# A change to a kernel

A Trainium2 kernel in Tile. Each change is traced through the code before it is run; then its result is given, and at the end why.

## The inputs

From the reference program:

~~~python
D_MODEL = 1024
BATCH = 1
SEQ = 512
DEPTH = 2
N_A = DEPTH // 2
N_B = DEPTH - N_A
DIFF_HEADS = 8
DIFF_HEAD_DIM = 64
DIFF_V_DIM = 2 * DIFF_HEAD_DIM
DIFF_QK_WIDTH = DIFF_HEADS * 2 * DIFF_HEAD_DIM
DIFF_V_WIDTH = DIFF_HEADS * DIFF_V_DIM
MLA_HEADS = 8
MLA_NOPE = 128
MLA_ROPE = 64
MLA_V = 128
Q_LORA = 384
KV_LORA = 256
D_FF = 4 * D_MODEL
ROPE_THETA = 10000.0
EPS = 1e-6
SUBLN_EPS = 1e-5
Q_BLOCK = 128
kernel_name = "yoco_diffattn_mla_hybrid"
_drawn_inputs = setup_inputs
def setup_inputs(seed: int = 0) -> dict:
    key = jax.random.key(seed)
    ks = jax.random.split(key, 24)
    return {
        "x": jax.random.normal(ks[0], (BATCH, SEQ, D_MODEL), jnp.float32),
        "attn_norm_g": _g(ks[1], (DEPTH, D_MODEL)),
        "w_qkv_a": _w(ks[2], (N_A, D_MODEL, 2 * DIFF_QK_WIDTH + DIFF_V_WIDTH), D_MODEL),
        "lambda_q1": 0.1 * jax.random.normal(ks[3], (N_A, DIFF_HEAD_DIM), jnp.float32),
        "lambda_k1": 0.1 * jax.random.normal(ks[4], (N_A, DIFF_HEAD_DIM), jnp.float32),
        "lambda_q2": 0.1 * jax.random.normal(ks[5], (N_A, DIFF_HEAD_DIM), jnp.float32),
        "lambda_k2": 0.1 * jax.random.normal(ks[6], (N_A, DIFF_HEAD_DIM), jnp.float32),
        "subln_g": _g(ks[7], (N_A, DIFF_V_DIM)),
        "w_o_a": _w(ks[8], (N_A, DIFF_V_WIDTH, D_MODEL), DIFF_V_WIDTH),
        "kv_in_norm_g": _g(ks[9], (D_MODEL,)),
        "w_dkv": _w(ks[10], (D_MODEL, KV_LORA + MLA_ROPE), D_MODEL),
        "kv_norm_g": _g(ks[11], (KV_LORA,)),
        "w_ukv": _w(ks[12], (KV_LORA, MLA_HEADS * (MLA_NOPE + MLA_V)), KV_LORA),
        "w_dq": _w(ks[13], (N_B, D_MODEL, Q_LORA), D_MODEL),
        "q_norm_g": _g(ks[14], (N_B, Q_LORA)),
        "w_uq": _w(ks[15], (N_B, Q_LORA, MLA_HEADS * (MLA_NOPE + MLA_ROPE)), Q_LORA),
        "w_o_b": _w(ks[16], (N_B, MLA_HEADS * MLA_V, D_MODEL), MLA_HEADS * MLA_V),
        "mlp_norm_g": _g(ks[17], (DEPTH, D_MODEL)),
        "w_up": _w(ks[18], (DEPTH, D_MODEL, D_FF), D_MODEL),
        "w_down": _w(ks[19], (DEPTH, D_FF, D_MODEL), D_FF),
        "final_norm_g": _g(ks[20], (D_MODEL,)),
    }
def setup_inputs(seed=0):
    import zlib
    import numpy as np
    out = dict(_drawn_inputs(seed))
    spreads = {}
    factors = {'lambda_q1': 2.863,
     'lambda_q2': 8.0,
     'subln_g': 3.788,
     'kv_in_norm_g': 8.0,
     'kv_norm_g': 8.0,
     'q_norm_g': 8.0,
     'mlp_norm_g': 2.678,
     'final_norm_g': 2.941}
    for name, (base, spread) in spreads.items():
        noise = np.random.default_rng([zlib.crc32(name.encode()), seed]).standard_normal(out[name].shape)
        drawn = base * np.exp(spread * noise) if base else spread * noise
        out[name] = __import__('jax').numpy.asarray(drawn.astype(out[name].dtype))
    for name, factor in factors.items():
        out[name] = (out[name] * factor).astype(out[name].dtype)
    return out
~~~

## The kernel

This version passes the check below.

~~~python
import math
from contextlib import ExitStack
import numpy as np
import concourse.bass as bass
import concourse.tile as tile
from concourse import mybir
from concourse._compat import with_exitstack
F32 = mybir.dt.float32
F32R = mybir.dt.float32r
AF = mybir.ActivationFunctionType
ALU = mybir.AluOpType
P = 128
T = 512
NT = T // P
D = 1024
KD = D // P
DFF = 4096
NH = 8
HD = 64
EPS = 1e-6
SUBLN_EPS = 1e-5
LAMBDA_INIT = 0.8 - 0.6 * math.exp(-0.3 * 0)
SCALE_A = HD ** -0.5
SCALE_B = (128 + 64) ** -0.5
MASKED = -1e30
G_ATTN_A, G_ATTN_B, G_MLP_A, G_MLP_B, G_KVIN, G_KV, G_Q, G_SUB = 0, 8, 16, 24, 32, 40, 42, 45
G_ROWS = 46
class Weights:
    RAW, DEPTH = 4, 3
    def __init__(self, nc, pool, size):
        self.nc, self.pool, self.size = nc, pool, size
        self.specs, self.raws, self.parts = [], [], []
        self.taken = 0
        self.eng = nc.vector
    def add(self, name, shape, loads, cols=None, outs=None, eng=None):
        self.specs.append((name, shape, loads, cols, outs, eng or self.eng))
        return len(self.specs) - 1
    def tile(self, dt, name, tag, shape, bufs):
        n = shape[1] * shape[2]
        assert n <= self.size, (name, shape)
        t = self.pool.tile([P, self.size], dt, name=name, tag=tag, bufs=bufs)
        return t[:, :n].rearrange("p (a b) -> p a b", b=shape[2])
    def load(self, upto):
        while len(self.raws) < min(upto, len(self.specs)):
            name, shape, loads, *_ = self.specs[len(self.raws)]
            raw = self.tile(F32, name + "r", "raw", shape, self.RAW)
            for to, src in loads:
                self.nc.sync.dma_start(raw[to], src)
            self.raws.append(raw)
    def prep(self, upto):
        while len(self.parts) < min(upto, len(self.specs)):
            n = len(self.parts)
            self.load(n + 1)
            name, shape, _, cols, outs, eng = self.specs[n]
            to = (P, shape[1], cols or shape[2])
            h = self.tile(F32R, name + "h", "wh", to, self.DEPTH)
            l = self.tile(F32R, name + "l", "wl", to, self.DEPTH)
            raw = self.raws[n]
            for d, v in outs or [(lambda t: t, lambda t: t)]:
                self.nc.scalar.copy(d(h), v(raw))
                eng.tensor_sub(d(l), v(raw), d(h).bitcast(F32))
            self.parts.append((h, l))
            self.raws[n] = None
            self.load(n + 1 + self.RAW)
    def get(self, n):
        assert n == self.taken, (n, self.taken, self.specs[n][0])
        self.taken += 1
        self.prep(n + 1)
        got, self.parts[n] = self.parts[n], None
        return got
    def ahead(self):
        self.prep(self.taken + 1)
class Filler:
    def __init__(self, jobs):
        self.gen = self.chain(jobs)
        self.left = sum(c for c, _ in jobs)
        self.debt = 0.0
    @staticmethod
    def chain(jobs):
        for _, job in jobs:
            yield from job()
    def pull(self, us):
        self.debt += us
        while self.debt > 0:
            c = next(self.gen, None)
            if c is None:
                self.left = self.debt = 0.0
                return
            self.debt -= c
            self.left -= c
    def drain(self):
        self.pull(1e9)
class Later:
    def __init__(self):
        self.now, self.count, self.due = 0.0, 0, []
    def add(self, us, fn):
        self.count += 1
        self.due.append((self.now + us, self.count, fn))
        self.due.sort(key=lambda d: d[:2])
    def spent(self, us):
        self.now += us
        while self.due and self.due[0][0] <= self.now:
            self.due.pop(0)[2]()
    def flush(self):
        while self.due:
            self.due.pop(0)[2]()
class Weave:
    def __init__(self):
        self.active = []
    def tick(self, share, fill):
        n = max(1, len(self.active))
        for t in list(self.active):
            if next(t, StopIteration) is StopIteration:
                self.active.remove(t)
            else:
                fill.pull(share / n)
        if not self.active:
            fill.pull(share)
    def run(self, tasks, per, fill, settle=0):
        ticks = len(tasks) * per
        n = 0
        while n < ticks or settle and self.active:
            if n % per == 0 and n < ticks:
                self.active.insert(0, tasks[n // per])
            self.tick(fill.left / max(1, ticks + settle - n), fill)
            n += 1
        fill.drain()
def side(jobs, task, every):
    fill = Filler(jobs)
    while next(task, StopIteration) is not StopIteration:
        fill.pull(every)
    fill.drain()
ALL = slice(None)
UNIT = 1152
PASS = 0.000422
SPACE = 0.7
ROPE_US = 6.5
PER, LAG_P, LAG_T, LAG_O, LAG_N = 2, 1, 2, 2, 1
SETTLE_A, SETTLE_B = 8, 4
OP_TAGS = ("acc", "s", "acc", "s", "acc")
@with_exitstack
def trunk(ctx: ExitStack, tc: tile.TileContext, io: dict, out: bass.AP):
    nc = tc.nc
    PSUM = bass.MemoryType.PSUM
    const = ctx.enter_context(tc.tile_pool(name="const", bufs=1))
    wp = ctx.enter_context(tc.tile_pool(name="wp", bufs=1))
    ap = ctx.enter_context(tc.tile_pool(name="ap", bufs=1))
    ps = ctx.enter_context(tc.tile_pool(name="ps", bufs=1, space=PSUM))
    NBIG = 46
    BANKS = {"acc": 3, "s": 2, "tr": 2, "o": 1}
    def big(name, dt=F32):
        return ap.tile([P, T], dt, name=name, tag="big", bufs=NBIG)
    def small(name, n=8):
        return ap.tile([P, n], F32, name=name, tag="small", bufs=48)
    def bank(name, tag):
        return ps.tile([P, T], F32, name=name, tag=tag, bufs=BANKS[tag])
    def xs_set(name):
        t = [[ap.tile([P, 4, T], F32R, name=f"{name}{n}{m}", tag="xs", bufs=4) for m in "hl"] for n in range(2)]
        return t, [tuple(t[c // 4][m][:, c % 4, :] for m in range(2)) for c in range(KD)]
    W = Weights(nc, wp, UNIT)
    later = Later()
    def w_view(w, c0, n, k0, nk):
        return w.rearrange("(k p) m -> p k m", p=P)[:, k0:k0 + nk, c0:c0 + n]
    def w_unit(w, c0, n, k0, nk, name, **kw):
        return W.add(name, (P, nk, n), [((ALL,), w_view(w, c0, n, k0, nk))], **kw)
    def w_units(w, c0, n, name, k0=0, nk=KD, step=4):
        return [(w_unit(w, c0, n, k, min(step, k0 + nk - k), f"{name}_{k}"), k - k0, min(step, k0 + nk - k))
                for k in range(k0, k0 + nk, step)]
    def rsqrt_cols(dst, ms, eps, scale=None):
        n = ms.shape[1]
        e = small("rs_e", n)
        if scale is None:
            nc.vector.tensor_scalar_add(e, ms, eps)
        else:
            nc.vector.tensor_scalar(e, ms, scale, eps, op0=ALU.mult, op1=ALU.add)
        nc.gpsimd.tensor_tensor(dst, e, mhalf.to_broadcast([P, n]), op=ALU.pow)
    def transposes(dst, src_of, n=NT):
        for i in range(n):
            nc.tensor.transpose(dst[:, i * P:(i + 1) * P], src_of(i), ident)
    def row_wide(cols, name):
        wide = big(name + "_w")
        nc.vector.tensor_copy(wide.rearrange("p (i q) -> p i q", q=P),
                              cols.unsqueeze(2).to_broadcast([P, NT, P]))
        return wide
    def row_ps(wide, name):
        dst = bank(name + "_ps", "tr")
        transposes(dst, lambda i: wide[:, i * P:(i + 1) * P])
        return dst
    def split_into(h, l, src, scale=None):
        if scale is None:
            nc.scalar.copy(h, src)
            nc.vector.tensor_sub(l, src, h.bitcast(F32))
        else:
            nc.scalar.activation(h, src, AF.Copy, scale=scale)
            nc.vector.scalar_tensor_tensor(l, src, scale, h.bitcast(F32), op0=ALU.mult, op1=ALU.subtract)
    def split(src, name, scale=None):
        h, l = big(name + "h", F32R), big(name + "l", F32R)
        split_into(h, l, src, scale)
        return h, l
    def mm3(dst, a, b, start, stop):
        (ah, al), (bh, bl) = a, b
        nc.tensor.matmul(dst, ah, bh, start=start, stop=False)
        nc.tensor.matmul(dst, ah, bl, start=False, stop=False)
        nc.tensor.matmul(dst, al, bh, start=False, stop=stop)
        us = 3 * PASS * max(256, dst.shape[-1])
        later.spent(us)
        return us
    def sub(pair, *idx):
        return tuple(t[idx] for t in pair)
    def square_sum(src, accum, first):
        if first:
            nc.scalar.activation(accum, src, AF.Square)
        else:
            sq = big("sq")
            nc.scalar.activation(sq, src, AF.Square)
            nc.gpsimd.tensor_add(accum, accum, sq)
    def col_sums(src, dst, name):
        pair = split(src, name)
        yield
        d = bank(name + "ps", "tr")
        for i in range(NT):
            cols = slice(i * P, (i + 1) * P)
            nc.tensor.matmul(d[:, 2 * i:2 * i + 2], pair[0][:, cols], ones, start=True, stop=False)
            nc.tensor.matmul(d[:, 2 * i:2 * i + 2], pair[1][:, cols], ones, start=False, stop=True)
        nc.vector.tensor_copy(dst, d[:, 0:2 * NT:2])
    def project(units, xs, name, done, n_m=2):
        nk = sum(n for _, _, n in units)
        def job():
            dsts = [bank(f"{name}_{m}", "acc") for m in range(n_m)]
            for u, k0, n in units:
                w = W.get(u)
                for m in range(n_m):
                    for k in range(n):
                        yield mm3(dsts[m], sub(w, ALL, k, slice(m * P, (m + 1) * P)), xs[k0 + k],
                                  k0 + k == 0, k0 + k == nk - 1)
                        if m == k == 0:
                            W.ahead()
                    if k0 + n == nk:
                        done(m, dsts[m])
        return nk * n_m * 3 * PASS * T, job
    def values(units, wsel, xs, nk, rcol, got, name):
        def job(ws=None):
            if ws is None:
                ws = [(W.get(u), k0, n) for u, k0, n in units]
            for pr in range(2):
                vh, vl = big(f"{name}vh{pr}", F32R), big(f"{name}vl{pr}", F32R)
                dst = bank(f"{name}vps{pr}", "acc")
                for ii in range(2):
                    tok = slice((2 * pr + ii) * P, (2 * pr + ii + 1) * P)
                    for w, k0, n in ws:
                        for k in range(n):
                            yield mm3(dst[:, ii * 256:(ii + 1) * 256], sub(xs[k0 + k], ALL, tok),
                                      wsel(w, k), k0 + k == 0, k0 + k == nk - 1)
                for ii in range(2):
                    def part(ii=ii, dst=dst, vh=vh, vl=vl, pr=pr):
                        cols = slice(ii * 256, (ii + 1) * 256)
                        split_into(vh[:, cols], vl[:, cols], dst[:, cols], rcol[:, 2 * pr + ii:2 * pr + ii + 1])
                    later.add(ii * SPACE, part)
                got.append((vh, vl))
            W.ahead()
        return nk * NT * 3 * PASS * 256, job
    def v_of(got):
        return lambda hh: lambda j: sub(got[j // 2], ALL, slice((j % 2) * 256 + hh * P, (j % 2) * 256 + (hh + 1) * P))
    def out_proj(w, heads, h0, n, finish, name, tags=("acc",)):
        step = 2
        units = [w_unit(w, m * P, step * P, h0, n, f"{name}w{h0}{m}") for m in range(0, KD, step)]
        def job():
            for at, u in enumerate(units):
                wu = W.get(u)
                for m in range(step):
                    c = step * at + m
                    dst = bank(f"{name}{h0}{c}", tags[c % len(tags)])
                    for k in range(n):
                        yield mm3(dst, sub(wu, ALL, k, slice(m * P, (m + 1) * P)), heads[h0 + k], k == 0, k == n - 1)
                        if m == k == 0:
                            W.ahead()
                    nc.vector.tensor_add(res[:, c, :], dst, res[:, c, :])
                    if finish is not None:
                        finish(c)
        return n * KD * 3 * PASS * T, job
    HALVES = (slice(0, HD), slice(HD, P))
    def stack_q(t, name):
        got = []
        for c in range(2):
            own, other = HALVES[c], HALVES[1 - c]
            s = big(f"{name}s{c}", F32R)
            nc.scalar.copy(s[own, :], t[own, :])
            nc.vector.tensor_sub(s[other, :], t[own, :], s[own, :].bitcast(F32))
            got.append(s)
        return got
    def stack_k(t, name):
        rest = big(f"{name}l", F32R)
        got = []
        for c in range(2):
            own, other = HALVES[c], HALVES[1 - c]
            s = big(f"{name}d{c}", F32R)
            nc.scalar.copy(s[own, :], t[own, :])
            nc.vector.tensor_sub(rest[own, :], t[own, :], s[own, :].bitcast(F32))
            nc.vector.tensor_copy(s[other, :], s[own, :])
            got.append(s)
        return got, rest
    def mm2(dst, q, k, rest, c, tok, n, start):
        own = HALVES[c]
        nc.tensor.matmul(dst, q[:, tok], k[:, :n], start=start, stop=False)
        nc.tensor.matmul(dst, q[own, tok], rest[own, :n], start=False, stop=True)
        later.spent(2 * PASS * max(256, n))
    def rope(src, tabs, got, name, parts=split):
        cosr, sinr = tabs
        t, sw = big(name + "t"), big(name + "sw")
        def swap(b):
            o = (b ^ 1) * 32
            nc.scalar.copy(sw[b * 32:(b + 1) * 32, :], src[o:o + 32, :])
        def turn():
            nc.gpsimd.tensor_mul(sw, sw, sinr)
            nc.gpsimd.tensor_add(t, t, sw)
        for b in range(4):
            later.add(b * SPACE, lambda b=b: swap(b))
        later.add(SPACE, lambda: nc.vector.tensor_mul(t, src, cosr))
        later.add(4 * SPACE, turn)
        later.add(ROPE_US, lambda: got.append(parts(t, name)))
    def tables(rb, name):
        cosr, sinr = big(name + "c"), big(name + "s")
        nc.vector.tensor_mul(cosr, cos0, rb)
        nc.vector.tensor_mul(sinr, sin0, rb)
        return cosr, sinr
    def wait(ticks):
        for _ in range(ticks):
            yield
    def softmax_parts(s, i, scale, total, name):
        n = P * (i + 1)
        st = small(name + "st", 1)
        sm = big(name + "sm")
        nc.vector.tensor_tensor_reduce(
            sm[:, :n], s[:, :n], mask[:, T - n:], -scale, 3e38, ALU.add, ALU.min, st)
        nc.scalar.activation(sm[:, :n], sm[:, :n], AF.Exp, bias=st, scale=-1.0, accum_out=total)
        return sm
    class Head:
        def __init__(self, name, at, quarter, hh):
            self.name, self.at, self.quarter, self.hh = name, at, quarter, hh
            self.o = self.a = None
    def attend(hd, a, i):
        name, gq, ii = hd.name, i // 2, i % 2
        if ii == 0:
            hd.a = [ap.tile([P, 4, 2 * P], F32R, name=f"{name}at{n}{gq}", tag=f"at{n}", bufs=2) for n in "hl"]
        ath, atl = hd.a
        tr = bank(f"{name}tr{i}", "tr")
        transposes(tr, lambda j: a[:, j * P:(j + 1) * P], i + 1)
        cols = (ALL, slice(0, i + 1), slice(ii * P, (ii + 1) * P))
        src = tr[:, :(i + 1) * P].rearrange("p (j q) -> p j q", q=P)
        nc.scalar.copy(ath[cols], src)
        nc.vector.tensor_sub(atl[cols], src, ath[cols].bitcast(F32))
        if ii == 0:
            return
        yield from wait(LAG_O)
        if gq == 0:
            hd.o = bank(name + "o", "o")
        vs = hd.quarter.vs(hd.hh)
        for j in range(i + 1):
            lo = P if j == i else 0
            mm3(hd.o[:, gq * 2 * P + lo:(gq + 1) * 2 * P], vs(j), (ath[:, j, lo:], atl[:, j, lo:]), j == 0, j == i)
    def task_a(hd, i, heads):
        name, n, tok = hd.name, P * (i + 1), slice(i * P, (i + 1) * P)
        q, k = hd.quarter.qs[hd.hh], hd.quarter.ks[hd.hh]
        tot = small(name + "tot", 2)
        got = []
        for c in range(2):
            s = bank(f"{name}s{i}{c}", "s")
            mm2(s[:, :n], q[c], k[0][c], k[1], c, tok, n, True)
            got.append(softmax_parts(s, i, SCALE_A, tot[:, c:c + 1], f"{name}{i}{c}"))
        yield from wait(LAG_P)
        p0, p1 = got
        rc = small(name + "rc", 2)
        nc.vector.reciprocal(rc, tot)
        nc.vector.tensor_scalar(p1[:, :n], p1[:, :n], rc[:, 1:2], nlam, op0=ALU.mult, op1=ALU.mult)
        nc.vector.scalar_tensor_tensor(p0[:, :n], p0[:, :n], rc[:, 0:1], p1[:, :n], op0=ALU.mult, op1=ALU.add)
        yield from wait(LAG_T)
        yield from attend(hd, p0, i)
        if i < NT - 1:
            return
        yield from wait(LAG_N)
        osb = big(name + "osb")
        nc.scalar.copy(osb, hd.o)
        yield from wait(LAG_N)
        otok = bank(name + "otok", "tr")
        transposes(otok, lambda j: osb[:, j * P:(j + 1) * P])
        ss, r = small(name + "ss", 4), small(name + "r", 4)
        junk = big(name + "junk")
        for j in range(NT):
            cols = slice(j * P, (j + 1) * P)
            nc.scalar.activation(junk[:, cols], otok[:, cols], AF.Square, accum_out=ss[:, j:j + 1])
        rsqrt_cols(r, ss, SUBLN_EPS, 1.0 / P)
        yield from wait(LAG_N)
        wide = row_wide(r, name + "rb")
        yield from wait(LAG_N)
        rbo = row_ps(wide, name + "rb")
        nc.vector.scalar_tensor_tensor(osb, osb, gsub, rbo, op0=ALU.mult, op1=ALU.mult)
        heads[hd.at] = split(osb, name + "on")
    def task_b(hd, i, heads):
        name, n, tok = hd.name, P * (i + 1), slice(i * P, (i + 1) * P)
        qt = hd.quarter
        s = bank(f"{name}s{i}", "s")
        mm3(s[:, :n], sub(qt.qs[hd.hh], ALL, tok), sub(qt.ks[hd.hh], ALL, slice(0, n)), True, False)
        mm2(s[:, :n], qt.qr[0][hd.hh], *krs[0], hd.hh, tok, n, False)
        tot, rcp = small(name + "tot", 1), small(name + "rc", 1)
        p = softmax_parts(s, i, SCALE_B, tot, f"{name}{i}")
        yield from wait(LAG_P)
        nc.vector.reciprocal(rcp, tot)
        nc.vector.tensor_scalar_mul(p[:, :n], p[:, :n], rcp)
        yield from wait(LAG_T)
        yield from attend(hd, p, i)
        if i == NT - 1:
            yield from wait(LAG_N)
            heads[hd.at] = split(hd.o, name + "on")
    w_qkv = io["w_qkv_a"].rearrange("o d m -> (o d) m")
    w_oa = io["w_o_a"].rearrange("o d m -> (o d) m")
    w_dkv, w_ukv = io["w_dkv"], io["w_ukv"]
    w_dq = io["w_dq"].rearrange("o d m -> (o d) m")
    w_uq = io["w_uq"].rearrange("o d m -> (o d) m")
    w_ob = io["w_o_b"].rearrange("o d m -> (o d) m")
    class Quarter:
        def __init__(self):
            self.qs, self.ks, self.v = [], [], []
            self.vs = v_of(self.v)
            self.qr = []
    xs_a, xs_m0, xs_q, xs_kv, xs_m1 = [], [], [], [], []
    rt, heads_a, heads_b = [], [None] * NH, [None] * NH
    r0 = small("r0", 4)
    def qkv_jobs(qt, v_first):
        q = Quarter()
        def v_job():
            return values(w_units(w_qkv, 2 * D + 256 * qt, 256, f"wv{qt}"), lambda w, k: sub(w, ALL, k),
                          xs_a, KD, r0, q.v, f"va{qt}")
        jobs = [v_job()] if v_first else []
        for at, nm, got, parts in ((0, "q", q.qs, stack_q), (D, "k", q.ks, stack_k)):
            jobs.append(project(w_units(w_qkv, at + 256 * qt, 256, f"w{nm}{qt}"), xs_a, f"{nm}{qt}",
                                lambda m, dst, nm=nm, got=got, parts=parts: rope(dst, rt, got, f"{nm}{qt}{m}", parts)))
        if not v_first:
            jobs.append(v_job())
        return q, jobs
    def split_for(xm, gi, ssq):
        def finish(c):
            split_into(*xm[c], res[:, c, :], g(gi + c))
            square_sum(res[:, c, :], ssq[0], c == 0)
        return finish
    ssq_m0, ssq_b, ssq_m1 = [], [], []
    W.eng = nc.gpsimd
    quarters_a, fill_a = [], []
    q, first_a = qkv_jobs(0, True)
    quarters_a.append(q)
    for qt in range(3):
        q, js = qkv_jobs(qt + 1, False)
        quarters_a.append(q)
        fill_a.append(js)
    fill_a.append([out_proj(w_oa, heads_a, 0, 4, None, "oa")])
    W.eng = nc.vector
    last_a = [out_proj(w_oa, heads_a, 4, 4, split_for(xs_m0, G_MLP_A, ssq_m0), "oa", OP_TAGS)]
    r2b = []
    def hidden(w_up, xs, half, hid, name):
        def done(m, dst):
            a = big(name + "a")
            nc.scalar.activation(a, dst, AF.Relu)
            nc.vector.tensor_mul(a, dst, a)
            hid.append(split(a, name + "h"))
        return [project(w_units(w_up, half * 2048 + mp * 256, 256, f"{name}u{half}{mp}"), xs, f"{name}u{half}{mp}", done)
                for mp in range(8)]
    def down_features(w_dn, hid, half, finish, name):
        def done(mp, m, dst):
            c = 2 * mp + m
            t = big(name + "t")
            nc.vector.tensor_mul(t, dst, r2b[0])
            (nc.gpsimd if half == 0 else nc.vector).tensor_add(res[:, c, :], res[:, c, :], t)
            if finish is not None:
                finish(c)
        return [project(w_units(w_dn, mp * 256, 256, f"{name}d{half}{mp}", k0=16 * half, nk=16), hid, f"{name}d{half}{mp}",
                        lambda m, dst, mp=mp: done(mp, m, dst)) for mp in range(4)]
    def finish_b(c):
        split_into(*xs_q[c], res[:, c, :], g(G_ATTN_B + c))
        xs_kv.append(split(res[:, c, :], f"xkv{c}", g(G_KVIN + c)))
        square_sum(res[:, c, :], ssq_b[0], c == 0)
    hid0 = [[], []]
    up0, down0 = [None, None], [None, None]
    for half in range(2):
        up0[half] = hidden(io["w_up"][0], xs_m0, half, hid0[half], "m0")
        down0[half] = down_features(io["w_down"][0], hid0[half], half, finish_b if half else None, "m0")
    us, cs = [], []
    ssq_u, ssq_c = [], []
    krs, kr_raw, tkq = [], [], {}
    def u_done(m, dst):
        us.append(split(dst, f"u{m}", g(G_Q + m)))
        square_sum(dst, ssq_u[0], m == 0)
    def c_done(m, dst):
        cs.append(split(dst, f"c{m}", g(G_KV + m)))
        square_sum(dst, ssq_c[0], m == 0)
    dq = project(w_units(w_dq, 0, 384, "wdq", step=3), xs_q, "dq", u_done, n_m=3)
    dkv = project(w_units(w_dkv, 0, 256, "wdkv"), xs_kv, "dkv", c_done)
    twice = [(lambda t, b=b: t[:, :, b * HD:(b + 1) * HD], lambda t: t) for b in range(2)]
    kr_u = w_unit(w_dkv, 256, HD, 0, KD, "wkr", cols=P, outs=twice)
    krj = project([(kr_u, 0, KD)], xs_kv, "kr", lambda m, dst: rope(dst, tkq["k"], krs, "kr"), n_m=1)
    def kvq_jobs(qt):
        q = Quarter()
        def pairs(w, k, at):
            return sub(w, ALL, k, slice(at, at + P))
        def heads_mul(kind, units, sel, xin, nk, got, nm):
            def job():
                w = W.get(units)
                for hh in range(2):
                    dst = bank(f"{nm}{qt}{hh}", "acc")
                    for k in range(nk):
                        yield mm3(dst, pairs(w, k, sel(hh)), xin[k], k == 0, k == nk - 1)
                    if hh == 0:
                        W.ahead()
                    t = big(nm + "t")
                    nc.vector.tensor_mul(t, dst, tkq[kind])
                    got.append(split(t, f"{nm}{qt}{hh}"))
                if kind == "rq":
                    dst = bank(f"qr{qt}", "acc")
                    for k in range(nk):
                        yield mm3(dst, pairs(w, k, 2 * P), xin[k], k == 0, k == nk - 1)
                    rope(dst, tkq["q"], q.qr, f"qr{qt}", stack_q)
                else:
                    w4 = tuple(t.rearrange("p k (h m) -> p k h m", h=2) for t in w)
                    _, v = values(None, lambda w, k: sub(w, ALL, k, ALL, slice(P, 2 * P)), xin, nk, tkq["rc"], q.v, f"vb{qt}")
                    yield from v([(w4, 0, nk)])
            return (2 * nk + (nk if kind == "rq" else nk * 2)) * 3 * PASS * T, job
        outs = [
            (lambda t: t[:, :, 0:2 * P].rearrange("p k (h m) -> p k h m", h=2),
             lambda t: t.rearrange("p k (h m) -> p k h m", h=2)[:, :, :, 0:P]),
            (lambda t: t[:, :, 2 * P:3 * P].rearrange("p k (h m) -> p k h m", h=2),
             lambda t: t.rearrange("p k (h m) -> p k h m", h=2)[:, :, :, P:P + HD]),
        ]
        uq = w_unit(w_uq, 384 * qt, 384, 0, 3, f"wuq{qt}", outs=outs)
        ukv = w_unit(w_ukv, 512 * qt, 512, 0, 2, f"wukv{qt}")
        return q, [heads_mul("rq", uq, lambda hh: hh * P, us, 3, q.qs, "qn"),
                   heads_mul("rc_b", ukv, lambda hh: hh * 2 * P, cs, 2, q.ks, "kn")]
    W.eng = nc.gpsimd
    quarters_b, fill_b = [], []
    q, first_b = kvq_jobs(0)
    quarters_b.append(q)
    for qt in range(3):
        q, js = kvq_jobs(qt + 1)
        quarters_b.append(q)
        fill_b.append(js)
    fill_b.append([out_proj(w_ob, heads_b, 0, 4, None, "ob")])
    W.eng = nc.vector
    last_b = [out_proj(w_ob, heads_b, 4, 4, split_for(xs_m1, G_MLP_B, ssq_m1), "ob", OP_TAGS)]
    hid1 = [[], []]
    r2c = small("r2c", 4)
    rtok = []
    fss = const.tile([P, NT, 2], F32, name="fss")
    fr = const.tile([P, NT], F32, name="fr")
    out_d = out.rearrange("o (i p) d -> (o i) p d", p=P)
    def down_tokens(w_dn, hid, half, fc, last):
        units = [(w_unit(w_dn, fc * T, T, 16 * half + k, 2, f"m1d{half}{fc}_{k}"), k) for k in range(0, 16, 2)]
        tags = ("s", "s", "tr", "tr") if (half + fc) % 2 else ("acc", "acc", "acc", "o")
        late = 2 if last else 0
        def job():
            dsts = [bank(f"m1d{half}{fc}{i}", t) for i, t in enumerate(tags)]
            def mul(i, w, k):
                for kk in range(2):
                    yield mm3(dsts[i], sub(hid[k + kk], ALL, slice(i * P, (i + 1) * P)), sub(w, ALL, kk),
                              k + kk == 0, k + kk == 15)
            for u, k in units[:8 - late]:
                w = W.get(u)
                for i in range(NT):
                    yield from mul(i, w, k)
                    if i == 1:
                        W.ahead()
                    if k == 14:
                        token_done(i, dsts[i], half, fc)
            ws = [(W.get(u), k) for u, k in units[8 - late:]]
            for i in range(NT if late else 0):
                for w, k in ws:
                    yield from mul(i, w, k)
                token_done(i, dsts[i], half, fc)
        return 16 * NT * 3 * PASS * T, job
    def token_done(i, dst, half, fc):
        t = rtok[i][fc]
        nc.vector.scalar_tensor_tensor(t, dst, r2c[:, i:i + 1], t, op0=ALU.mult, op1=ALU.add)
        if half == 0:
            return
        junk = big("fjunk")
        nc.scalar.activation(junk, t, AF.Square, accum_out=fss[:, i, fc:fc + 1])
        if fc == 0:
            nc.gpsimd.tensor_mul(t, t, gfin[:, :T])
            return
        s = small("fs", 1)
        f = fr[:, i:i + 1]
        nc.vector.tensor_add(s, fss[:, i, 0:1], fss[:, i, 1:2])
        rsqrt_cols(f, s, EPS, 1.0 / D)
        o0 = rtok[i][0]
        nc.scalar.activation(o0, o0, AF.Copy, scale=f)
        nc.scalar.dma_start(out_d[i][:, :T], o0)
        nc.vector.scalar_tensor_tensor(t, t, f, gfin[:, T:], op0=ALU.mult, op1=ALU.mult)
        nc.sync.dma_start(out_d[i][:, T:], t)
    up1, down1 = [None, None], [None, None]
    for half in range(2):
        up1[half] = hidden(io["w_up"][1], xs_m1, half, hid1[half], "m1")
        down1[half] = [down_tokens(io["w_down"][1], hid1[half], half, fc, half == 1 and fc == 1) for fc in range(2)]
    x_d = io["x"].rearrange("o (i p) d -> (o i) p d", p=P)
    xt = [[big(f"xt{i}{n}") for n in range(2)] for i in range(NT)]
    def load_x(i, eng):
        for n in range(2):
            eng.dma_start(xt[i][n], x_d[i][:, n * T:(n + 1) * T])
    load_x(0, nc.sync)
    ident = const.tile([P, P], F32, name="ident")
    nc.scalar.dma_start(ident, io["c_ident"])
    grow = const.tile([G_ROWS, P], F32, name="grow")
    for name, row, n in (
        ("attn_norm_g", G_ATTN_A, 16), ("mlp_norm_g", G_MLP_A, 16), ("kv_in_norm_g", G_KVIN, 8),
        ("kv_norm_g", G_KV, 2), ("q_norm_g", G_Q, 3), ("subln_g", G_SUB, 1),
    ):
        src = io[name]
        if len(src.shape) == 2:
            src = src.rearrange("l d -> (l d)")
        nc.scalar.dma_start(grow[row:row + n, :], src.rearrange("(r p) -> r p", p=P))
    W.load(2)
    for i in range(1, NT):
        load_x(i, nc.sync)
    W.load(4)
    cos0 = const.tile([P, T], F32, name="cos0")
    sin0 = const.tile([P, T], F32, name="sin0")
    mask = const.tile([P, T], F32, name="mask")
    lam4 = const.tile([P, 4, HD], F32, name="lam4")
    gfin = const.tile([P, D], F32, name="gfin")
    mhalf = const.tile([P, 1], F32, name="mhalf")
    nc.vector.memset(mhalf, -0.5)
    ones = const.tile([P, 2], F32R, name="ones")
    nc.vector.memset(ones.bitcast(F32), 1.0)
    gps = bank("gps", "o")
    nc.tensor.transpose(gps[:, :G_ROWS], grow, ident[:G_ROWS, :G_ROWS])
    gcol = const.tile([P, G_ROWS], F32, name="gcol")
    nc.scalar.copy(gcol, gps[:, :G_ROWS])
    def g(i):
        return gcol[:, i:i + 1]
    res = const.tile([P, KD, T], F32, name="res")
    xa, pairs_a = xs_set("xa")
    xs_a += pairs_a
    ss0 = small("ss0", 8)
    def turn_x(i):
        tok = slice(i * P, (i + 1) * P)
        for n in range(2):
            tr = bank(f"xT{i}{n}", "tr")
            transposes(tr, lambda c: xt[i][n][:, c * P:(c + 1) * P])
            tr4 = tr.rearrange("p (c q) -> p c q", q=P)
            x32 = big(f"x32{i}{n}")
            x4 = x32.rearrange("p (c q) -> p c q", q=P)
            nc.vector.tensor_mul(x4, tr4, gcol[:, G_ATTN_A + 4 * n:G_ATTN_A + 4 * n + 4].unsqueeze(2).to_broadcast([P, 4, P]))
            if n:
                nc.scalar.copy(res[:, 4 * n:4 * n + 4, tok], tr4)
            else:
                nc.vector.tensor_copy(res[:, 4 * n:4 * n + 4, tok], tr4)
            h, l = xa[n]
            nc.scalar.copy(h[:, :, tok], x4)
            (nc.gpsimd if n else nc.vector).tensor_sub(l[:, :, tok], x4, h[:, :, tok].bitcast(F32))
    def sum_x(i):
        junk = big(f"junk{i}")
        for n in range(2):
            nc.scalar.activation(junk, xt[i][n], AF.Square, accum_out=ss0[:, 2 * i + n:2 * i + n + 1])
        if i % 2:
            ms = small("ms0", 2)
            nc.vector.tensor_add(ms, ss0[:, 2 * i - 2:2 * i + 2:2], ss0[:, 2 * i - 1:2 * i + 2:2])
            rsqrt_cols(r0[:, i - 1:i + 1], ms, EPS, 1.0 / D)
    fill = Filler(first_a)
    v_tile = first_a[0][0] / NT
    turn_x(0)
    W.prep(2)
    for i in range(1, NT):
        turn_x(i)
        sum_x(i - 1)
        if i < NT - 1:
            fill.pull(v_tile)
    sum_x(NT - 1)
    nc.scalar.dma_start(cos0, io["c_cos"])
    nc.scalar.dma_start(sin0, io["c_sin"])
    nc.scalar.dma_start(mask, io["c_mask"])
    for n, name in enumerate(("lambda_q1", "lambda_k1", "lambda_q2", "lambda_k2")):
        nc.scalar.dma_start(lam4[:, n, :], io[name].broadcast_to([P, HD]))
    nc.scalar.dma_start(gfin, io["final_norm_g"].rearrange("(o d) -> o d", o=1).broadcast_to([P, D]))
    wide = row_wide(r0, "rb0")
    lprod = const.tile([P, 2, HD], F32, name="lprod")
    lsum = const.tile([P, 2], F32, name="lsum")
    nc.vector.tensor_mul(lprod, lam4[:, 0::2, :], lam4[:, 1::2, :])
    nc.vector.reduce_sum(lsum, lprod, axis=mybir.AxisListType.X)
    lexp = const.tile([P, 2], F32, name="lexp")
    nc.scalar.activation(lexp, lsum, AF.Exp)
    nlam = const.tile([P, 1], F32, name="nlam")
    nc.vector.tensor_sub(nlam, lexp[:, 1:2], lexp[:, 0:1])
    nc.vector.tensor_scalar_add(nlam, nlam, -LAMBDA_INIT)
    gsub = const.tile([P, 1], F32, name="gsub")
    nc.vector.tensor_scalar_mul(gsub, g(G_SUB), 1.0 - LAMBDA_INIT)
    fill.pull(2 * v_tile)
    rt += tables(row_ps(wide, "rb0"), "ta")
    fill.drain()
    weave = Weave()
    for qt in range(4):
        tasks = [task_a(hd, i, heads_a)
                 for hd in (Head(f"a{qt}{hh}", 2 * qt + hh, quarters_a[qt], hh) for hh in range(2)) for i in range(NT)]
        fill = Filler(fill_a[qt])
        if qt == 0:
            fill.pull(5.0)
        later.flush()
        weave.run(tasks, PER, fill, SETTLE_A if qt == 3 else 0)
    _, pairs_m = xs_set("xm")
    xs_m0 += pairs_m
    ssq_m0.append(big("ssq_m0"))
    Filler(last_a).drain()
    def mlp_scale(ssq, r2, name):
        ssc, r = small(name + "ssc", 4), small(name + "r", 4)
        yield from col_sums(ssq, ssc, name + "cs")
        rsqrt_cols(r, ssc, EPS, 1.0 / D)
        nc.vector.tensor_mul(r2, r, r)
        yield
    def scale0():
        yield
        r2 = small("m0r2", 4)
        yield from mlp_scale(ssq_m0[0], r2, "m0")
        w = row_wide(r2, "m0rb")
        yield
        t = big("m0r2b")
        nc.scalar.copy(t, row_ps(w, "m0rb"))
        r2b.append(t)
    side(up0[0], scale0(), 10.0)
    Filler(down0[0] + up0[1]).drain()
    _, pairs_q = xs_set("xq")
    xs_q += pairs_q
    ssq_b.append(big("ssq_b"))
    Filler(down0[1]).drain()
    rB, r2B = small("rB", 4), small("r2B", 4)
    ssq_u.append(big("ssq_u"))
    ssq_c.append(big("ssq_c"))
    def scale_b():
        s = small("bssc", 4)
        yield from col_sums(ssq_b[0], s, "csb")
        rsqrt_cols(rB, s, EPS, 1.0 / D)
        nc.vector.tensor_mul(r2B, rB, rB)
        w = row_wide(rB, "rbB")
        yield
        tkq["k"] = tables(row_ps(w, "rbB"), "tk")
    def latent_scale(ssq, n, name):
        s, r = small(name + "s", 4), small(name + "r", 4)
        yield from col_sums(ssq, s, name + "cs")
        nc.vector.tensor_mul(s, s, r2B)
        rsqrt_cols(r, s, EPS, 1.0 / n)
        nc.vector.tensor_mul(r, r, rB)
        w = row_wide(r, name + "rb")
        yield
        t = big(name + "rbs")
        nc.scalar.copy(t, row_ps(w, name + "rb"))
        return r, t
    def scale_u():
        _, tkq["rq"] = yield from latent_scale(ssq_u[0], 384, "lq")
        yield
        tkq["q"] = tables(tkq["rq"], "tq")
    def scale_c():
        tkq["rc"], tkq["rc_b"] = yield from latent_scale(ssq_c[0], 256, "lc")
    def stages(gen, *at):
        for us in at:
            later.add(us, lambda: next(gen, None))
    stages(scale_b(), 5.0, 8.5, 12.0)
    stages(scale_u(), 20.5, 23.5, 27.0, 28.5)
    stages(scale_c(), 28.0, 31.0, 34.5)
    Filler([dq, dkv, krj] + first_b).drain()
    for qt in range(4):
        tasks = [task_b(hd, i, heads_b)
                 for hd in (Head(f"b{qt}{hh}", 2 * qt + hh, quarters_b[qt], hh) for hh in range(2)) for i in range(NT)]
        fill = Filler(fill_b[qt])
        if qt == 0:
            fill.pull(3.0)
        later.flush()
        weave.run(tasks, PER, fill, SETTLE_B if qt == 3 else 0)
    _, pairs_m = xs_set("xn")
    xs_m1 += pairs_m
    ssq_m1.append(big("ssq_m1"))
    Filler(last_b).drain()
    def scale1():
        yield
        yield from mlp_scale(ssq_m1[0], r2c, "m1")
        for i in range(NT):
            rtok.append([big(f"rt{i}{n}") for n in range(2)])
            for n in range(2):
                tr = bank(f"rT{i}{n}", "tr")
                transposes(tr, lambda c: res[:, 4 * n + c, i * P:(i + 1) * P])
                nc.scalar.copy(rtok[i][n], tr)
                yield
    side(up1[0], scale1(), 4.0)
    Filler(down1[0] + up1[1] + down1[1]).drain()
_INS = [
    "x", "attn_norm_g", "w_qkv_a", "lambda_q1", "lambda_k1", "lambda_q2", "lambda_k2", "subln_g", "w_o_a",
    "kv_in_norm_g", "w_dkv", "kv_norm_g", "w_ukv", "w_dq", "q_norm_g", "w_uq", "w_o_b",
    "mlp_norm_g", "w_up", "w_down", "final_norm_g",
]
def _constants():
    f = np.float32
    pos = np.arange(T, dtype=f)
    inv = (f(10000.0) ** (-np.arange(0, HD, 2, dtype=f) / f(HD))).astype(f)
    ang = (pos[:, None] * inv[None, :]).astype(f)
    cos, sin = np.cos(ang).astype(f).T, np.sin(ang).astype(f).T
    mask = np.zeros((P, T), f)
    mask[:, T - P:] = np.where(np.arange(P)[None, :] <= np.arange(P)[:, None], f(0), f(MASKED))
    return {
        "c_ident": np.eye(P, dtype=f),
        "c_cos": np.ascontiguousarray(np.concatenate([cos] * 4)),
        "c_sin": np.ascontiguousarray(np.concatenate([-sin, sin] * 2)),
        "c_mask": mask,
    }
def kernel(**inputs):
    import concourse.bacc as bacc
    from concourse.bass_utils import run_bass_kernel_spmd
    nc = bacc.Bacc("TRN2", target_bir_lowering=False, num_devices=1, dynamic_dma_scratch_size=1024)
    arrays, io = {}, {}
    given = {n: np.ascontiguousarray(inputs[n]) for n in _INS}
    given.update(_constants())
    for name, a in given.items():
        arrays[f"in_{name}"] = a
        io[name] = nc.dram_tensor(f"in_{name}", a.shape, mybir.dt.from_np(a.dtype), kind="ExternalInput").ap()
    out = nc.dram_tensor("out", (1, T, D), F32, kind="ExternalOutput").ap()
    with tile.TileContext(nc) as tc:
        trunk(tc, io, out)
    r = run_bass_kernel_spmd(nc, [arrays], core_ids=[0])
    return r.results[0]["out"]
~~~

## The check

Each version is built for the chip and then run in the instruction-level simulator with its race detector on. The run must end, and the outputs must be finite and agree with the reference within bounds. A version can fail by a data race, a semaphore race, a deadlock, NaN or inf, wrong values, a read of memory that it has not written, or a refusal by the build. The simulator fills memory that was never written with NaN and refuses most reads of bytes that still belong to an earlier tile. Tile gives a tile its slot at its first write; tiles of one tag take their slots in the order in which the code first writes them, while other ready work may be reordered; a deadlock over slots is found when the kernel is built.

## Change 1, to the kernel above

~~~diff
--- before.py
+++ after.py
@@ -135,7 +135,9 @@
 PASS = 0.000422
 SPACE = 0.7
 ROPE_US = 6.5
-PER, LAG_P, LAG_T, LAG_O, LAG_N = 2, 1, 2, 2, 1
+WARM = 14
+PER, LAG_P, LAG_T, LAG_O = 2, 1, 2, 2
+LAG_N = (1, 1, 3, 1)
 SETTLE_A, SETTLE_B = 8, 4
 OP_TAGS = ("acc", "s", "acc", "s", "acc")
 @with_exitstack
@@ -377,10 +379,10 @@
         yield from attend(hd, p0, i)
         if i < NT - 1:
             return
-        yield from wait(LAG_N)
+        yield from wait(LAG_N[0])
         osb = big(name + "osb")
         nc.scalar.copy(osb, hd.o)
-        yield from wait(LAG_N)
+        yield from wait(LAG_N[1])
         otok = bank(name + "otok", "tr")
         transposes(otok, lambda j: osb[:, j * P:(j + 1) * P])
         ss, r = small(name + "ss", 4), small(name + "r", 4)
@@ -389,9 +391,9 @@
             cols = slice(j * P, (j + 1) * P)
             nc.scalar.activation(junk[:, cols], otok[:, cols], AF.Square, accum_out=ss[:, j:j + 1])
         rsqrt_cols(r, ss, SUBLN_EPS, 1.0 / P)
-        yield from wait(LAG_N)
+        yield from wait(LAG_N[2])
         wide = row_wide(r, name + "rb")
-        yield from wait(LAG_N)
+        yield from wait(LAG_N[3])
         rbo = row_ps(wide, name + "rb")
         nc.vector.scalar_tensor_tensor(osb, osb, gsub, rbo, op0=ALU.mult, op1=ALU.mult)
         heads[hd.at] = split(osb, name + "on")
@@ -409,7 +411,7 @@
         yield from wait(LAG_T)
         yield from attend(hd, p, i)
         if i == NT - 1:
-            yield from wait(LAG_N)
+            yield from wait(LAG_N[0])
             heads[hd.at] = split(hd.o, name + "on")
     w_qkv = io["w_qkv_a"].rearrange("o d m -> (o d) m")
     w_oa = io["w_o_a"].rearrange("o d m -> (o d) m")
@@ -431,6 +433,8 @@
             return values(w_units(w_qkv, 2 * D + 256 * qt, 256, f"wv{qt}"), lambda w, k: sub(w, ALL, k),
                           xs_a, KD, r0, q.v, f"va{qt}")
         jobs = [v_job()] if v_first else []
+        if v_first:
+            W.specs[0] = W.specs[0][:-1] + (nc.vector,)
         for at, nm, got, parts in ((0, "q", q.qs, stack_q), (D, "k", q.ks, stack_k)):
             jobs.append(project(w_units(w_qkv, at + 256 * qt, 256, f"w{nm}{qt}"), xs_a, f"{nm}{qt}",
                                 lambda m, dst, nm=nm, got=got, parts=parts: rope(dst, rt, got, f"{nm}{qt}{m}", parts)))
@@ -601,37 +605,56 @@
     def load_x(i, eng):
         for n in range(2):
             eng.dma_start(xt[i][n], x_d[i][:, n * T:(n + 1) * T])
-    load_x(0, nc.sync)
     ident = const.tile([P, P], F32, name="ident")
-    nc.scalar.dma_start(ident, io["c_ident"])
-    grow = const.tile([G_ROWS, P], F32, name="grow")
-    for name, row, n in (
-        ("attn_norm_g", G_ATTN_A, 16), ("mlp_norm_g", G_MLP_A, 16), ("kv_in_norm_g", G_KVIN, 8),
-        ("kv_norm_g", G_KV, 2), ("q_norm_g", G_Q, 3), ("subln_g", G_SUB, 1),
-    ):
-        src = io[name]
-        if len(src.shape) == 2:
-            src = src.rearrange("l d -> (l d)")
-        nc.scalar.dma_start(grow[row:row + n, :], src.rearrange("(r p) -> r p", p=P))
-    W.load(2)
-    for i in range(1, NT):
-        load_x(i, nc.sync)
-    W.load(4)
+    gcol = const.tile([P, G_ROWS], F32, name="gcol")
     cos0 = const.tile([P, T], F32, name="cos0")
     sin0 = const.tile([P, T], F32, name="sin0")
     mask = const.tile([P, T], F32, name="mask")
     lam4 = const.tile([P, 4, HD], F32, name="lam4")
     gfin = const.tile([P, D], F32, name="gfin")
+    def gain_rows(to, *names):
+        at = 0
+        for name, n in names:
+            src = io[name]
+            if len(src.shape) == 2:
+                src = src.rearrange("l d -> (l d)")
+            nc.sync.dma_start(to[at:at + n, :], src.rearrange("(r p) -> r p", p=P))
+            at += n
+    def gain_cols(rows, n, at):
+        gps = bank(f"gps{at}", "o")
+        nc.tensor.transpose(gps[:, :n], rows, ident[:n, :n])
+        nc.scalar.copy(gcol[:, at:at + n], gps[:, :n])
+    def g(i):
+        return gcol[:, i:i + 1]
+    grow_attn = const.tile([16, P], F32, name="grow_attn")
+    grow_rest = const.tile([G_ROWS - 16, P], F32, name="grow_rest")
+    load_x(0, nc.sync)
+    nc.scalar.dma_start(ident, io["c_ident"])
+    gain_rows(grow_attn, ("attn_norm_g", 16))
+    W.load(2)
+    for i in range(1, NT):
+        load_x(i, nc.sync)
+    W.load(4)
+    gain_rows(grow_rest, ("mlp_norm_g", 16), ("kv_in_norm_g", 8), ("kv_norm_g", 2), ("q_norm_g", 3), ("subln_g", 1))
+    nc.sync.dma_start(cos0, io["c_cos"])
+    nc.sync.dma_start(sin0, io["c_sin"])
+    nc.sync.dma_start(mask, io["c_mask"])
+    for n, name in enumerate(("lambda_q1", "lambda_k1", "lambda_q2", "lambda_k2")):
+        nc.sync.dma_start(lam4[:, n, :], io[name].broadcast_to([P, HD]))
+    nc.sync.dma_start(gfin, io["final_norm_g"].rearrange("(o d) -> o d", o=1).broadcast_to([P, D]))
     mhalf = const.tile([P, 1], F32, name="mhalf")
     nc.vector.memset(mhalf, -0.5)
     ones = const.tile([P, 2], F32R, name="ones")
     nc.vector.memset(ones.bitcast(F32), 1.0)
-    gps = bank("gps", "o")
-    nc.tensor.transpose(gps[:, :G_ROWS], grow, ident[:G_ROWS, :G_ROWS])
-    gcol = const.tile([P, G_ROWS], F32, name="gcol")
-    nc.scalar.copy(gcol, gps[:, :G_ROWS])
-    def g(i):
-        return gcol[:, i:i + 1]
+    idle = big("idle", F32R)
+    nc.vector.memset(idle.bitcast(F32), 0.0)
+    warm = bank("warm", "s")
+    for _ in range(WARM):
+        nc.tensor.matmul(warm, idle[:, :P], idle, start=True, stop=True)
+    lexp = const.tile([P, 2], F32, name="lexp")
+    nc.scalar.activation(lexp[:, 0:1], mhalf, AF.Exp)
+    with tc.high_priority():
+        gain_cols(grow_attn, 16, G_ATTN_A)
     res = const.tile([P, KD, T], F32, name="res")
     xa, pairs_a = xs_set("xa")
     xs_a += pairs_a
@@ -662,7 +685,8 @@
             rsqrt_cols(r0[:, i - 1:i + 1], ms, EPS, 1.0 / D)
     fill = Filler(first_a)
     v_tile = first_a[0][0] / NT
-    turn_x(0)
+    with tc.high_priority():
+        turn_x(0)
     W.prep(2)
     for i in range(1, NT):
         turn_x(i)
@@ -670,18 +694,12 @@
         if i < NT - 1:
             fill.pull(v_tile)
     sum_x(NT - 1)
-    nc.scalar.dma_start(cos0, io["c_cos"])
-    nc.scalar.dma_start(sin0, io["c_sin"])
-    nc.scalar.dma_start(mask, io["c_mask"])
-    for n, name in enumerate(("lambda_q1", "lambda_k1", "lambda_q2", "lambda_k2")):
-        nc.scalar.dma_start(lam4[:, n, :], io[name].broadcast_to([P, HD]))
-    nc.scalar.dma_start(gfin, io["final_norm_g"].rearrange("(o d) -> o d", o=1).broadcast_to([P, D]))
+    gain_cols(grow_rest, G_ROWS - 16, 16)
     wide = row_wide(r0, "rb0")
     lprod = const.tile([P, 2, HD], F32, name="lprod")
     lsum = const.tile([P, 2], F32, name="lsum")
     nc.vector.tensor_mul(lprod, lam4[:, 0::2, :], lam4[:, 1::2, :])
     nc.vector.reduce_sum(lsum, lprod, axis=mybir.AxisListType.X)
-    lexp = const.tile([P, 2], F32, name="lexp")
     nc.scalar.activation(lexp, lsum, AF.Exp)
     nlam = const.tile([P, 1], F32, name="nlam")
     nc.vector.tensor_sub(nlam, lexp[:, 1:2], lexp[:, 0:1])
@@ -814,7 +832,7 @@
         arrays[f"in_{name}"] = a
         io[name] = nc.dram_tensor(f"in_{name}", a.shape, mybir.dt.from_np(a.dtype), kind="ExternalInput").ap()
     out = nc.dram_tensor("out", (1, T, D), F32, kind="ExternalOutput").ap()
-    with tile.TileContext(nc) as tc:
+    with tile.TileContext(nc, linearize=True) as tc:
         trunk(tc, io, out)
     r = run_bass_kernel_spmd(nc, [arrays], core_ids=[0])
     return r.results[0]["out"]
~~~

### Trace

1. The diff, in its order.
   - Constants: `WARM = 14`; `LAG_N` becomes the tuple `(1, 1, 3, 1)`.
   - `task_a` and `task_b`: each wait takes one element of the tuple. This moves `osb`, `r`, `wide` and `tr` use in time.
   - `qkv_jobs`: `W.specs[0]` has its engine replaced by `nc.vector`.
   - Loads: `grow` becomes `grow_attn` (16 rows) and `grow_rest` (30 rows); `gcol` moves up; cos, sin, mask, lambda and gfin DMAs move to the sync queue.
   - New `idle` (tag "big"), `warm` (PSUM tag "s") with 14 matmuls, and an Exp into `lexp[:, 0:1]`.
   - `gain_cols` runs twice through tag "o"; `tc.high_priority()` is placed around the first and around `turn_x(0)`.
   - `TileContext(nc, linearize=True)`, which concerns every tag and its slots.

2. Is a scalar use of `LAG_N` left, so that `range` gets a tuple? The uses are four in `task_a`, indices 0 to 3, and one in `task_b`, index 0. None remains bare.

3. Timing of a last task started at tick s: scores s, normalise s+1, transposes s+3, value matmuls s+5, `osb` s+6, `otok` s+7, `wide` s+10, `rbo` and split s+11 (formerly s+9). Does the single "o" bank clash? The next head has its i=1 task at s+4 and first writes `hd.o` at s+9; the old one is last read at s+6. `otok` and `rbo` are read in the same step that writes them, so two "tr" banks suffice. With settle 8, a tail reaching tick 25 passes `ticks + settle` = 24, but `max(1, ...)` guards the division and the loop continues while `self.active`. Closed by `while n < ticks or settle and self.active`.

4. Are `heads_a` ready? `fill_a[3]` uses heads 0 to 3. Head 3 starts its last task at tick -2 of qt=2 and ends at tick 9 of qt=2. Heads 4 to 7 are used only after the settled run. Closed.

5. `W.specs[0]`: `v_job()` has already called `w_units`, whose `W.add` stored the first entry with the engine last. `[:-1] + (nc.vector,)` keeps six fields, and `prep` unpacks six. The subtraction is SBUF to SBUF, legal on VectorE.

6. Gains: `gain_rows(grow_attn, ...)` fills rows 0:16. The rest fills 16+8+2+3+1 = 30 rows, equal to `G_ROWS - 16`. Row order matches `G_MLP_A` 16, `G_KVIN` 32, `G_KV` 40, `G_Q` 42, `G_SUB` 45. Is any column of 16 and up read before its copy? `turn_x` reads columns 0:8. The first later one is `g(G_SUB)` for `gsub`, after `gain_cols(grow_rest, G_ROWS - 16, 16)`. The transpose takes [30,128] with `ident[:30, :30]`. Closed.

7. Warm-up: `nc.vector.memset(idle.bitcast(F32), 0.0)` writes all 512 columns before the matmuls read them. The output is [128,512] fp32, 2 KiB, which the Trainium skill (PSUM) gives as one bank and the limit of one matmul. No later code reads `warm`, and one "s" bank of two is used. `idle` is free after the 14 matmuls, so it does not stay among the 46 slots. The early Exp writes `lexp[:, 0:1]` from `mhalf`, already set by memset; the later Exp overwrites both columns before `nlam` reads them. Closed.

8. Moved DMAs have their own const tiles, each filled whole before use. They follow `W.load(4)`, which fills the four "raw" slots without waiting for a free one. Nothing ahead of them in code order needs a freed raw slot. Closed.

9. `linearize=True`. By its name it holds scheduling to the code's own order. Its implementation is not printed. The question is whether the passing kernel ever needs a later instruction to run first to free a slot. Smaller tags first.
   - "raw": `self.load(n + 1 + self.RAW)` follows the last read of raw n.
   - "wh"/"wl": `values` holds two units and `ahead` prepares a third; 3 slots.
   - "acc": a project holds two; m=0's rope reads finish 2.1 us after `done`, while m=1's last four triples take 4 x 0.648 = 2.6 us. `dq` takes three and reads them in `u_done` before `dkv` writes.
   - "at": at most two live. These hold in code order.

10. "big" in the attention of path A, late in qt=2: heads 0 to 3 take 8, `rt` 2, quarter 2's remainder 5+4, quarter 3 up to 14, `osb`, `junk` and about 3 score tiles. That is about 38, below 46. The longer `LAG_N[2]` does not exhaust the tag.

11. "big" in the first MLP. `hidden` gives 8 projects x 2 features x (h, l) = 32 tiles for `hid0[1]`. During `down0[1]`, `finish_b` adds `xs_kv.append(split(...))`, two tiles a feature, kept for dkv. Also live are `r2b[0]` (read by every `done`) and `ssq_b[0]` (accumulated throughout).
   - First trip, mp=0, m=0: 32+1+1 and `xkv0` = 36. Closed.
   - mp=2, m=0, c=4: 32 + 10 + 2 = 44, then `sq` makes 45, and it is released after the GpSimd add.
   - mp=2, m=1, c=5: `t` makes 45 and is released after the add to `res`. `xkv5` brings 32 + 12 + 2 = 46. Then `square_sum` calls `sq = big("sq")` and writes it: a 47th live tile.

12. Can any of the 46 be released before that `sq` in code order? Each `hid` tile is still to be read by mp=3, whose units cover `k0` = 0, 4, 8, 12 over all 16 pairs. `xkv0..5` are read by `dkv` and `krj` later; `r2b` by mp=3; `ssq_b` by `col_sums`. None is free. `NBIG = 46`, so `sq` waits.

13. Why does the version before hold? Its scheduler may issue the ready matmuls of mp=3 first. Once both features have read `hid[0]`, its two slots return and `sq` proceeds. Those matmuls need only weights and "acc" banks. The passing kernel thus relies on reordering exactly here.

14. With code order held, `sq` stands before the mp=3 matmuls and needs a slot only they can release: a cycle found at build. If the flag fixed only the order within each engine, the matmuls on TensorE could still go first; no printed line shows this.

15. Last mp of the same phase: at the final unit `hid[0..11]` is already released, so c=6 and c=7 fit. MLP 1: 32 `hid1` tiles plus 8 `rtok` plus `a` or `fjunk` and few others stay under 46. No second overshoot was found.

16. Weighing: the gains, warm-up, lags and moved DMAs close. The ordering flag meets a code-order demand of 47 tiles on 46 slots at c=5 of `finish_b`. The forecast is a slot deadlock at build; the doubt left is how strictly the flag orders engines against each other.

Verdict before the run: it deadlocks (chance of passing: 27 in 100).

### Result

The version deadlocked.

~~~text
DeadlockException: Deadlock detected!
Tile sq_5242 (needed by I-5243, InstActivation from kernel.py::217) is waiting for a slot of tag 'big' of pool 'ap' (bufs=46); all of that tag's slots are held by m0hh_4249, m0hh_4268, m0hh_4325, m0hh_4344, m0hh_4401, m0hh_4420, m0hh_4477, m0hh_4496, m0hh_4553, m0hh_4572, m0hh_4629, m0hh_4648, m0hh_4705, m0hh_4724, m0hh_4781, m0hh_4800, m0hl_4250, m0hl_4269, m0hl_4326, m0hl_4345, m0hl_4402, m0hl_4421, m0hl_4478, m0hl_4497, m0hl_4554, m0hl_4573, m0hl_4630, m0hl_4649, m0hl_4706, m0hl_4725, m0hl_4782, m0hl_4801, m0r2b_3360, ssq_b_4808, xkv0h_4924, xkv0l_4925, xkv1h_4946, xkv1l_4947, xkv2h_5068, x [cut]
If the tiles on a line above must be live at the same time, raise bufs= for their tag or give some of them another tag.
  line 835, in kernel: with tile.TileContext(nc, linearize=True) as tc:
~~~

## Trying a fix

Step 11 found it: `sq_5242` is the 47th tile at c=5. The holders are 32 `m0hh`/`m0hl`, `m0r2b_3360`, `ssq_b_4808` and, past the cut, likely `xkv0` to `xkv5`. Squaring before the kept `xkv` split lowers the peak without dropping `linearize=True`.

~~~diff
--- before.py
+++ after.py
@@ -480,6 +480,6 @@
     def finish_b(c):
         split_into(*xs_q[c], res[:, c, :], g(G_ATTN_B + c))
+        square_sum(res[:, c, :], ssq_b[0], c == 0)
         xs_kv.append(split(res[:, c, :], f"xkv{c}", g(G_KVIN + c)))
-        square_sum(res[:, c, :], ssq_b[0], c == 0)
     hid0 = [[], []]
     up0, down0 = [None, None], [None, None]
~~~

At c=5 the live tiles are 32+2+10 = 44; `t` and then `sq` each make 45 and are released, and `xkv5` brings exactly 46. At c=6 `hid[0..11]` has returned 24 slots. No space is added and both calls only read `res`. The margin is zero there. Path B's start of qt=2 counts to about 45, so a miscount there, or a later fault so far hidden, is the main risk. Chance of passing: 82 in 100.

The patched version passed the check.

The pass confirms that the moved line removes the reported deadlock, and no later fault showed; the patched version was not run on a chip. The patch cures the fault. It keeps `linearize=True`, every slot count and all the work, and gives up only the chance to run `split` for `xkv` ahead of the square in code order. That all 46 slots are full after `xkv5` is counted, not measured. The try placed all of `xkv0` to `xkv5` past the cut, but the message prints both tiles of `xkv0` and `xkv1` and the `h` tile of `xkv2` before it. Only the last seven holders are left out; that they are the other `xkv` tiles up to `xkv5` is counted from the code. Raising `NBIG` is another place to mend, if the space allows.

## Why change 1 failed

The deciding rule is the message's: a tile whose tag has every slot held waits until one is released. When the code's order is kept, that release has to come from an instruction written earlier; here the next ones were written later.

The version before the change has the same demand in code order. Likely the free scheduler protected it by issuing matmuls of mp=3 first; its order is not printed.

On a chip. The build stops while the instructions are being ordered, so no program exists and nothing reaches a chip.

The trace in hindsight. The forecast of a deadlock was right. Steps 11 and 12 decided it, and they hold.

Step 14 rested on an unprinted implementation. Its doubt is likely settled: the first weight unit of mp=3 is prepared ahead, so order within each engine alone would probably have let TensorE go on and release `hid` slots. The flag therefore likely held order across engines.

Step 10's "about 38" was an estimate; the reported stall lies in the later MLP. Step 13's account of the free schedule was inferred. The patched version passed with the flag kept, so the order by itself was not at fault, but the order together with the peak it met. No second fault showed.

To carry over. When a change makes Tile hold the code's order for a whole kernel, count each tag's live tiles in that order at the phases where long-lived outputs accumulate beside inputs still to be read, down to one-line temporaries. A count above `bufs` that passed before may have depended on reordering; writing the short-lived tile before the long-lived ones can lower the peak without another slot.
